# A change to a kernel

A Trainium2 kernel in raw Bass. Each change is traced through the code before it is run; then its result is given, and at the end why.

## The inputs

From the reference program:

~~~python
D_MODEL = 1024
BATCH = 1
SEQ = 256
DEPTH = 1
D_MIX = D_MODEL
D_A = D_MIX // 2
D_B = D_MIX - D_A
A_GROUPS = 8
A_GROUP_DIM = D_A // A_GROUPS
CHUNK = 128
B_HEADS = 8
HEAD_DIM = D_B // B_HEADS
DILATED_BRANCHES = ((128, 1), (512, 4), (2048, 16))
ROPE_THETA = 10000.0
D_IN = 2 * D_A + 3 * D_B
N_KEYS = 128
N_EXPERTS = N_KEYS * N_KEYS
PEER_HEADS = 8
PEER_TOPK = 16
D_KEY = 256
PEER_TOKEN_BLOCK = 128
EPS = 1e-6
DEPTH_2 = 2
CHUNK_2 = 64
QBLOCK = 128
HEAD_DIM_2 = 64
HEADS_A = 8
HEADS_B = 8
WIDTH_A = HEADS_A * HEAD_DIM_2
WIDTH_B = HEADS_B * HEAD_DIM_2
D_MIX_2 = WIDTH_A + WIDTH_B
IDX_HEADS = 8
IDX_DIM = 64
TOPK_MAX = 256
N_BUCKETS = 32
MAX_DISTANCE = 128
ALPHA = (2.0 * DEPTH_2) ** 0.25
DN_BETA = (8.0 * DEPTH_2) ** -0.25
LN_EPS = 1e-5
SPLIT_SIZES = (WIDTH_A, WIDTH_A, WIDTH_A, WIDTH_A,
               WIDTH_B, WIDTH_B, WIDTH_B, WIDTH_B,
               IDX_HEADS * IDX_DIM, IDX_DIM, IDX_HEADS)
N_IN = int(sum(SPLIT_SIZES))
def setup_inputs(seed=0):
    out = dict(first_inputs(seed))
    for name, value in second_inputs(seed + 1).items():
        if name != "x":
            out[name + "_2"] = value
    return out
def setup_inputs(seed=0):
    import zlib
    import numpy as np
    out = dict(_drawn_inputs(seed))
    spreads = {}
    factors = {'ln_v_g': 3.63,
     'ln_v_b': 3.498,
     'b_spatial': 3.227,
     'out_norm_a_g': 3.397,
     'out_norm_b_g': 3.49,
     'norm2_g': 3.085,
     'final_norm_g': 2.819,
     'rel_bias_2': 6.848}
    for name, (base, spread) in spreads.items():
        noise = np.random.default_rng([zlib.crc32(name.encode()), seed]).standard_normal(out[name].shape)
        drawn = base * np.exp(spread * noise) if base else spread * noise
        out[name] = __import__('jax').numpy.asarray(drawn.astype(out[name].dtype))
    for name, factor in factors.items():
        out[name] = (out[name] * factor).astype(out[name].dtype)
    return out
~~~

## The kernel

This version passes the check below. Parts that the changes do not touch are left out, as marked.

~~~python
import math
from contextlib import ExitStack
import numpy as np
import concourse.bass as bass
from concourse import mybir
F32 = mybir.dt.float32
F32R = mybir.dt.float32r
F16 = mybir.dt.float16
U32 = mybir.dt.uint32
ALU = mybir.AluOpType
ACT = mybir.ActivationFunctionType
AX = mybir.AxisListType
P = 128
T = 256
NB = T // P
D = 1024
KC = D // P
HD = 64
NH = 8
NK = 128
TOPK = 16
LAYERS = 2
EPS = 1e-6
LN_EPS = 1e-5
SCALE = HD ** -0.5
ALPHA = (2.0 * LAYERS) ** 0.25
BIG = 1e30
GONE = 3e38
SLOTS = 3
UNIT = 1024
TD = 224
TS = T - TD
HP_END = 2 * TD + TS
U_AHEAD = 74
BEFORE_PICKS = 45
PICKS_MOVED = 55
STAGE = 15
QUADS = TD // 4
AMID = NK - U_AHEAD
FIRST_AMID = 1
DOWN_TURNS = 20
GATE_PARTS = 2
GATE_SCALE = 2.0 ** 14
CLOCK_TURNS = (18, 8)
HOTS_BY_VECTOR = 2
IDX_TOPK = 64
N_PICK = IDX_TOPK // 8
BUCKETS = 32
SPAN = 2 * T
TABLE = NH * SPAN
def constants():
# ... lines 52 to 63 left out
    parts["iota"] = np.tile(np.arange(P), (P, 1))
# ... lines 65 to 80 left out
    where, at = {}, 0
# ... lines 82 to 85 left out
EARLY = 2 * NB * HD + NB * T + SPAN
U_IN = 0
U_OUT = U_IN + 20
U_QUERY = U_OUT + 8
U_PEER1 = U_QUERY + 16
U_AMID = U_PEER1 + U_AHEAD
U_DOWN = U_PEER1 + NK
U_LAYER = U_DOWN + NK
UNITS_PER_LAYER = 9 * 4 + 1 + 8
U_KI = [U_LAYER + layer * UNITS_PER_LAYER + 4 for layer in range(LAYERS)]
TURN_AT = 6 * DOWN_TURNS + 2
FOLD_AT = TURN_AT + 2
PARTS = 3
FIRST_CHUNKS = [4, 5, 6, 7, 0, 1, 2, 3]
FIRST_COLUMN = [7, 6, 0, 2, 3, 4, 1, 5]
GATE_BANKS, UP_BANKS = (2, 0), (3, 1)
GROUPS = P // TS
GATHERS = NK // GROUPS
GATHER_SLOTS = 3
FIRST_ADDED = 6
G_OUT, G_QUERY, G_LAYER, G_PER_LAYER = 5, 7, 11, 12
FIRST_GROUPS = ["q", "k", "v", "v_a", "u_a"]
FIRST_COLUMNS = (2, 3, 4, 1, 0)
def first_plan():
    before = {3: [("relative", 0)], 10: [("turned", 0)], 11: [("scores", 0)], 13: [("scores", 1), ("exps", 0)],
              15: [("probs", 0), ("exps", 1)], 16: [("values", 0), ("moments_v", 0)],
              17: [("probs", 1), ("root_v", 0), ("center_v", 0)], 18: [("values", 1), ("scale_v", 0)]}
    steps = []
    for n in range(4 * len(FIRST_GROUPS)):
        steps += before.get(n, []) + [("unit", n)]
        if n % 4 == 3:
            steps.append(("out", n // 4))
    return steps
OUT_ORDER = [(0, 2), (0, 3), (1, 2), (1, 3), (0, 0), (0, 1), (1, 0), (1, 1)]
OUT_WHOLE = len(OUT_ORDER) - SLOTS
LAYER_OUT = [(0, 0), (0, 1), (1, 0), (0, 2), (0, 3), (1, 1), (1, 2), (1, 3)]
LAYER_WHOLE = len(LAYER_OUT) - SLOTS
LAST_UNIT = 36
LAYER_GROUPS = ["qI", "kI", "qA", "kA", "qB", "kB", "vB", "vA", "gA", "gB"]
def layer_plan():
    before = {6: [("turn_w", 0)], 7: [("index", 0), ("top", 0)], 9: [("index", 1)], 10: [("bias", 0)],
              14: [("stick_z", 0)], 15: [("stick_z", 1)], 16: [("top", 1), ("stick_exp", 0)], 17: [("stick_exp", 1)],
              18: [("stick_ln", 0)], 19: [("stick_ln", 1)],
              20: [("stick_sp", 0), ("stick_sp", 1)], 21: [("tail", 0)], 22: [("tail", 1)],
              23: [("tail_exp", 0), ("scores", 0)], 24: [("tail_exp", 1)], 25: [("exps", 0)],
              27: [("probs", 0), ("bias", 1)], 28: [("values", 0)], 29: [("scores", 1)],
# ... lines 132 to 134 left out
        for part in range(1 if name == "kI" else 4):
# ... lines 136 to 139 left out
def amid_after(quad):
    if quad == QUADS - 1:
        return AMID - 1
    j = quad - FIRST_AMID
    return j if 0 <= j < AMID - 1 else None
def finished_before(quad):
    return min(max(0, quad - FIRST_AMID - 1), AMID - 1)
def gated_before(j):
    return TD if j == AMID - 1 else 4 * min(FIRST_AMID + j + 2, QUADS)
def added_after(col):
    when = [FIRST_ADDED + 18 * k // 5 for k in range(GATHERS)]
    return when.index(col) if col in when else None
def units_through(g):
    if g < G_OUT:
        return U_IN + 4 * (g + 1)
    if g < G_QUERY:
        return U_OUT + 4 * (g - G_OUT + 1)
    if g < G_LAYER:
        return U_QUERY + 4 * (g - G_QUERY + 1)
    layer, j = divmod(g - G_LAYER, G_PER_LAYER)
    return U_LAYER + layer * UNITS_PER_LAYER + (4 if j == 0 else 4 * j + 1)
def seat(h):
    return (h % 2) * (NH // 2) + h // 2
def program(nc, x, consts, cols, rows, wsT, bsT, skT, w_in, w_out, w_query, exp_u, exp_v, w2, w2_ki, w2_wi, w_out2,
            lng2, rel_bias, scratch, skewed, x_kept, out):
    where, _ = constants()
    with ExitStack() as ctx:
        sb = lambda name, shape, dt=F32: ctx.enter_context(nc.sbuf_tensor(name, shape, dt))
        psum = lambda name, shape: ctx.enter_context(nc.psum_tensor(name, shape, F32))
        sem = lambda name: ctx.enter_context(nc.semaphore(name))
        def home(first):
            n = (first - (nc.sbuf_base + 31) // 32 * 32) % 512
            if n:
                sb(f"gap{nc.sbuf_base}", [P, n // 4])
        flat = sb("H", [P, NK * T])
        H = flat[:, 0:NK * TD].rearrange("p (a t) -> p a t", t=TD)
# ... lines 176 to 178 left out
        def const(name):
            first, n = where[name]
            return cst_early[:, first:first + n] if first < EARLY else cst[:, first - EARLY:first - EARLY + n]
        ident, iota, suffix, ones = const("ident"), const("iota"), const("suffix"), const("ones")
# ... lines 183 to 186 left out
        X = sb("X", [P, NB, D])
        home(192)
        XTh = sb("XTh", [P, KC, T], F32R)
        XTl = sb("XTl", [P, KC, T], F32R)
        gain = sb("gain", [P, 4, KC])
        RB = sb("RB", [P, T])
        GF = sb("GF", [KC, P])
# ... lines 194 to 197 left out
        ringh = sb("ringh", [P, SLOTS, UNIT], F32R)
        ringl = sb("ringl", [P, SLOTS, UNIT], F32R)
        stat = sb("stat", [P, NB, 16])
        bn = sb("bn", [P, NB, 2, 6])
        nmax = sb("nmax", [P, NB, NH])
        lsum = sb("lsum", [P, NB, NH])
        rsum = sb("rsum", [P, NB, NH])
        PICKT = sb("PICKT", [P, 3, T])
        gs = sb("gs", [P, NB, 2, NH])
        home(192)
        HP = sb("HP", [P, PARTS, 512], F32R)
        WI = sb("WI", [P, NB, NH])
        zeros = sb("zeros", [P, P])
        primer = sb("primer", [P, 1])
        m8 = sb("m8", [P, 8])
        GP = sb("GP", [P, GATE_PARTS, T], F16)
        ln_eps = sb("ln_eps", [P, 1])
        at = [0]
        def place(n):
            v = flat[:, at[0]:at[0] + n]
            at[0] += n
            assert at[0] <= NK * T
            return v
        XN = place(2048).rearrange("p (b d) -> p b d", b=NB)
        SM = place(2048).rearrange("p (h s) -> p h s", h=NH)
        PT = place(2048).rearrange("p (h k t) -> p h k t", h=NH, k=NB)
        MIX = place(2048).rearrange("p (b d) -> p b d", b=NB)
        shared_end = at[0]
        keysT = place(2 * NK).rearrange("p (a k) -> p a k", a=2)
        UA = place(1024).rearrange("p (b d) -> p b d", b=NB)
        VA = place(1024).rearrange("p (b d) -> p b d", b=NB)
        ATT = place(1024).rearrange("p (b d) -> p b d", b=NB)
        VV = place(1024).rearrange("p (b d) -> p b d", b=NB)
        QK = place(2048).rearrange("p (b d) -> p b d", b=NB)
        QKT = place(2048).rearrange("p (c t) -> p c t", c=KC)
        WST = place(1024).rearrange("p (g q) -> p g q", g=NH)
        LV = place(1024)
        LVG, LVB = LV[:, 0:512], LV[:, 512:1024]
        ROT = place(1024).rearrange("p (n d) -> p n d", n=2)
# ... lines 237 to 241 left out
        FIRST_HOT = halves[:, 0:2 * 4 * P].rearrange("p (s n e) -> p s n e", s=2, n=4)
        GATED_HOT = halves[:, 2 * 4 * P:2 * 4 * P * (1 + GATE_PARTS)].rearrange("p (s n a e) -> p s n a e", s=2, n=4, a=GATE_PARTS)
        at[0] = 60 * TD
        QT = place(4096).rearrange("p (n t) -> p n t", n=2 * NH)
        SS = place(4096).rearrange("p (b n k) -> p b n k", b=NB, n=2 * NH)
        WK = place(4096).rearrange("p (b n k) -> p b n k", b=NB, n=2 * NH)
        CAND = WK.rearrange("p b n k -> p (b n k)").rearrange("p (b h k) -> p b h k", b=NB, h=NH)
        V16 = place(512).rearrange("p (b n k) -> p b n k", b=NB, n=2 * NH)
        IX = place(512).bitcast(U32).rearrange("p (b n k) -> p b n k", b=NB, n=2 * NH)
        IXF = place(512).rearrange("p (b n k) -> p b n k", b=NB, n=2 * NH)
        SC = place(256).rearrange("p (b h k) -> p b h k", b=NB, h=NH)
        CI = place(256).bitcast(U32).rearrange("p (b h k) -> p b h k", b=NB, h=NH)
        CH = IX.rearrange("p b (a h) k -> p a b h k", a=2)
        PICK = place(768).rearrange("p (a b n) -> p a b n", a=3, b=NB)
        CWK = QT.rearrange("p n t -> p (n t)").rearrange("p (b h k) -> p b h k", b=NB, h=NH)
        assert at[0] <= NK * TD
        at[0] = NK * TD
        GATHERED = [place(D) for _ in range(GATHER_SLOTS)]
        ACC = place(D)
        TAIL = ACC[:, 0:2 * STAGE * TS].rearrange("p (s c t) -> p s c t", s=2, c=STAGE)
        EF, E = GATHERED[1][:, 0:P], GATHERED[2].bitcast(U32)[:, 0:2 * P].rearrange("p (a n) -> p a n", a=2)
        IDX = RB[:, 0:64].bitcast(U32).rearrange("p (a n) -> p a n", a=2)
        ZD, GQ, GA, SEL = (RB[:, 32 * n:32 * n + 32] for n in range(2, 6))
        tail_h = nc.dram_tensor("tail_h", (P, NK * TS), F32, kind="Internal").ap()
        at[0] = shared_end
        FT = [place(1024).rearrange("p (c t) -> p c t", c=4) for _ in range(5)]
        QIT, QAT, KAT, QBT, KBT = FT
        KW, KD = place(256), PICKT[:, 2, :]
        TM = [place(1024).rearrange("p (b d) -> p b d", b=NB) for _ in range(4)]
        VAT, GAT, VBT, GBT = TM
        GATE_A, GATE_B = (g.rearrange("p b d -> p (b d)").rearrange("p (c t) -> p c t", c=4) for g in (GAT, GBT))
        MIXT = MIX.rearrange("p b d -> p (b d)").rearrange("p (c t) -> p c t", c=KC)
        Z = place(3072).rearrange("p (h q) -> p h q", h=NH)
        SP_ = place(3072).rearrange("p (h q) -> p h q", h=NH)
        EA = place(3072).rearrange("p (h q) -> p h q", h=NH)
        BT = place(3072).rearrange("p (h c) -> p h c", h=NH)
        BM = XN.rearrange("p b d -> p (b d)").rearrange("p (h s) -> p h s", h=NH)
        SCO = place(768).rearrange("p (n s) -> p n s", n=3)
        MASK = PICKT[:, 0:NB, :]
        FG = SM.rearrange("p h s -> p (h s)")[:, 0:D]
        LNW = place(2048)
        LNG, LNB = LNW[:, 0:D], LNW[:, D:2 * D]
        XTF = XN.rearrange("p b d -> p (b d)").rearrange("p (c t) -> p c t", c=KC)
        W4 = psum("W4", [P, 4, 512])
        A4 = psum("A4", [P, 4, 512])
        IOTA, TG = A4[:, 0, 0:P], A4[:, 2:4, 0:T]
        CF = W4[:, 3, :].rearrange("p (a b h k) -> p a b h k", a=2, b=NB, h=NH)
        EQ = A4[:, :, :].rearrange("p b n -> p (b n)").rearrange("p (h k j) -> p h k j", h=NH, k=TOPK)
        SECOND = A4[:, 0, 0:P].rearrange("p (h k) -> p h k", h=NH)
        W8 = W4[:, :, :].rearrange("p b (c t) -> p (b c) t", c=2)
        A8 = A4[:, :, :].rearrange("p b (c t) -> p (b c) t", c=2)
        DOWN = [W4[:, 0, :], W4[:, 1, :], W4[:, 2, :], W4[:, 3, :], A4[:, 2, :], A4[:, 3, :], A4[:, 0, :], A4[:, 1, :]]
# ... lines 294 to 304 left out
        tr_done, tr_act, tr_dve = sem("tr_done"), sem("tr_act"), sem("tr_dve")
# ... lines 306 to 316 left out
        h_final, xt_kept, v_done, v_back, end_gain = (sem(n) for n in ("h_final", "xt_kept", "v_done", "v_back", "end_gain"))
# ... lines 318 to 335 left out
        hi_done, lo_done, tr_lo = sem("hi_done"), sem("lo_done"), sem("tr_lo")
# ... lines 337 to 340 left out
        hh_done, hl_done = sem("hh_done"), sem("hl_done")
# ... lines 342 to 346 left out
            def load(src):
                u = unit[0]
                if u >= SLOTS:
                    sp.wait_ge(lo_done, u - SLOTS + 1)
                sp.dma_start(ring[:, u % SLOTS, :], src).then_inc(slot_in[u % SLOTS], 16)
                unit[0] += 1
# ... lines 353 to 403 left out
            def split_low(u):
                slot = u % SLOTS
                pool.wait_ge(hi_done, u + 1)
                pool.tensor_tensor(ringl[:, slot, :], ring[:, slot, :], ringh[:, slot, :].bitcast(F32), ALU.subtract)\
                    .then_inc(lo_done, 1)
# ... lines 409 to 436 left out
            def gather_rows(g):
                pool.indirect_dma_start(GATHERED[g % GATHER_SLOTS], None, exp_v.rearrange("a b d -> (a b) d"),
                                        bass.IndirectOffsetOnAxis(IDX[:, 0, g:g + 1], axis=0))\
                    .then_inc(gath_in[g % GATHER_SLOTS], 16)
            def gather_kept(g):
                pool.indirect_dma_start(ZD[:, g:g + 1], None, bass.AP(tail_h.tensor, 0, [[1, P * NK * TS], [1, 1]]),
                                        bass.IndirectOffsetOnAxis(IDX[:, 1, g:g + 1], axis=0))\
                    .then_inc(zd_in[g % GATHER_SLOTS], 16)
# ... lines 445 to 471 left out
        def _(pe):
            unit = [0]
            grp = [0]
            def used(ins):
                ins.then_inc(unit_used, 1)
                unit[0] += 1
            def product(dst, stationary, moving, start, stop):
                passes = ((0, 0), (0, 1), (1, 0))
                for n, (a, b) in enumerate(passes):
                    last = pe.matmul(dst, stationary[a], moving[b], start=start and n == 0, stop=stop and n == 2,
                                     skip_group_check=True)
                return last
            def begin_group():
                g = grp[0]
                if g >= 2:
                    pe.wait_ge(grp_free[g % 2], 2 * (g // 2))
                return 2 * (g % 2)
            def end_group():
                grp[0] += 1
# ... lines 491 to 505 left out
            def unit_cols(b0, j, first=None, final=None):
                first, final = j == 0 if first is None else first, j == 3 if final is None else final
                u = unit[0]
                wh, wl = (a[:, u % SLOTS, :].rearrange("p (k n) -> p k n", k=2) for a in (ringh, ringl))
                chunks = [(kk, m) for kk in range(2) for m in range(4)]
                pe.wait_ge(hi_done, u + 1)
                for kk, m in chunks:
                    k, f = 2 * j + kk, slice(m * P, (m + 1) * P)
                    pe.matmul(A8[:, 2 * b0 + m, :], wh[:, kk, f], XTh[:, k, :], start=first and kk == 0 and m % 2 == 0, stop=False,
                              skip_group_check=True)
                    pe.matmul(A8[:, 2 * b0 + m, :], wh[:, kk, f], XTl[:, k, :], start=False, stop=False,
                              skip_group_check=True)
                pe.wait_ge(lo_done, u + 1)
                for kk, m in chunks:
                    k, f = 2 * j + kk, slice(m * P, (m + 1) * P)
                    last = pe.matmul(A8[:, 2 * b0 + m, :], wl[:, kk, f], XTh[:, k, :], start=False,
                                     stop=final and kk == 1 and m % 2 == 1, skip_group_check=True)
                used(last)
            def group_rows(n=None):
                b0 = begin_group()
                for j in range(4):
                    if n is not None:
                        split_chunks(n, j)
                    unit_rows(b0, j)
                end_group()
            def group_cols(n=None):
                b0 = begin_group()
                for j in range(4):
                    if n is not None:
                        split_chunks(n, j)
                    unit_cols(b0, j)
                end_group()
            def keep_clock(spare, src, n):
                for c in range(n):
                    pe.transpose(spare, src[:, (c % KC) * P:(c % KC + 1) * P], ident)
            def transpose_pass(src, ready, before, spare=None):
                for tb in range(NB):
                    pe.wait_ge(ready, before + tb + 1)
                    for c in range(KC):
                        last = pe.transpose(W8[:, c, tb * P:(tb + 1) * P], src[:, tb, c * P:(c + 1) * P], ident)
                        if tb == NB - 1 and c % 2:
                            last.then_inc(tr_done, 1)
                    if spare is not None:
                        keep_clock(spare, src[:, 0, :], CLOCK_TURNS[tb])
            def split_chunks(n, j):
                pe.wait_ge(tr_lo, 4 * n + j + 1)
# ... lines 552 to 608 left out
            def turn_half(half, ready, before):
                for tb in range(NB):
                    pe.wait_ge(ready, before + tb + 1)
                    for c in range(4 * half, 4 * half + 4):
                        last = pe.transpose(W8[:, c, tb * P:(tb + 1) * P], MIX[:, tb, c * P:(c + 1) * P], ident)
                        if tb == NB - 1 and c % 2:
                            last.then_inc(tr_done, 1)
# ... lines 616 to 637 left out
            for n, (half, j) in enumerate(OUT_ORDER[:OUT_WHOLE]):
# ... lines 639 to 641 left out
                if n in (0, 2):
                    pe.wait_ge(grp_free[(G_OUT + half) % 2], 2 * ((G_OUT + half) // 2))
                pe.wait_ge(tr_lo, 4 + (j - 2) % 4 + 1)
                for tb in range(NB):
                    last = rows_part(U_OUT + n, 2 * ((G_OUT + half) % 2), j, tb, n in (0, 2), False)
                used(last)
            for tb in range(NB):
                for n, (half, j) in enumerate(OUT_ORDER[OUT_WHOLE:], OUT_WHOLE):
                    pe.wait_ge(tr_lo, 4 + (j - 2) % 4 + 1)
                    last = rows_part(U_OUT + n, 2 * ((G_OUT + half) % 2), j, tb, False, j == 1)
                    if tb == NB - 1:
# ... lines 653 to 669 left out
            def up_part(slot, dst, chunks):
                for k in chunks:
                    f = slice(k * P, (k + 1) * P)
                    last = product(dst, (ringh[:, slot, f], ringl[:, slot, f]), (XTh[:, k, :], XTl[:, k, :]),
                                   k == 0, k == KC - 1)
                return last
            def up(slot, bank):
                up_part(slot, W4[:, bank, 0:T], range(KC)).then_inc(unit_used, 1)
            def down_chunks(slot, part, chunks, first=False, final=False):
                for m in chunks:
                    f = slice(m * P, (m + 1) * P)
                    if first and m == UP_BANKS[(AMID - 1) % 2]:
                        pe.wait_ge(col_done, AMID)
                    pe.matmul(DOWN[m][:, 0:2 * TD], ringh[:, slot, f], HP[:, part, 0:2 * TD], start=first, stop=False,
                              skip_group_check=True)
                    last = pe.matmul(DOWN[m][:, TD:HP_END], ringl[:, slot, f], HP[:, part, TD:HP_END], start=False, stop=final,
                                     skip_group_check=True)
                    if final and m in FIRST_CHUNKS[1:-1:2]:
                        last.then_inc(pair_done, 1)
                return last
            def down(slot, part, first=False):
                down_chunks(slot, part, FIRST_COLUMN if first else range(KC), first).then_inc(unit_used, 1)
            def ahead(i, s):
                pe.wait_ge(lo_done, SLOTS * i + (U_PEER1 + s + 1))
                pe.wait_ge(u_gelu, SLOTS * i + (s + 1))
                up((U_PEER1 + s) % SLOTS, s)
# ... lines 696 to 706 left out
            pe.wait_ge(end_gain, 16)
            pe.transpose(A8[:, 4, 0:KC], GF[:], ident[0:KC, 0:KC]).then_inc(end_turned, 1)
            for col in range(U_AHEAD - SLOTS, U_AHEAD):
                ahead(col // SLOTS, col % SLOTS)
# ... lines 711 to 731 left out
            pe.wait_ge(lo_done, U_DOWN + 1)
            pe.wait_ge(hl_done, 1)
            down(U_DOWN % SLOTS, 0, first=True)
            pe.wait_ge(lo_done, U_DOWN + 2)
            pe.wait_ge(hl_done, 2)
            down((U_DOWN + 1) % SLOTS, 1)
            with pe.Fori(0, DOWN_TURNS) as i:
                for n in range(2, 8):
                    pe.wait_ge(lo_done, 6 * i + (U_DOWN + n + 1))
                    pe.wait_ge(hl_done, 6 * i + (n + 1))
                    down((U_DOWN + n) % SLOTS, n % PARTS)
            for n in range(6 * DOWN_TURNS + 2, NK):
                pe.wait_ge(lo_done, U_DOWN + n + 1)
                pe.wait_ge(hl_done, n + 1)
                slot, part = (U_DOWN + n) % SLOTS, n % PARTS
                if n < NK - 2:
                    down(slot, part)
                elif n == NK - 2:
                    down_chunks(slot, part, FIRST_CHUNKS[0:2])
                    pe.wait_ge(lo_done, U_LAYER)
                    pe.wait_ge(hl_done, NK)
                    down_chunks((U_DOWN + NK - 1) % SLOTS, (NK - 1) % PARTS, FIRST_CHUNKS[0:2], final=True)
                    down_chunks(slot, part, FIRST_CHUNKS[2:]).then_inc(unit_used, 1)
                else:
                    down_chunks(slot, part, FIRST_CHUNKS[2:], final=True).then_inc(unit_used, 1)
                if n == TURN_AT:
                    pe.wait_ge(x_in, 32)
                    for c in range(KC):
                        for tb in range(NB):
                            pe.matmul(DOWN[c][:, TD + tb * P:TD + (tb + 1) * P], X[:, tb, c * P:(c + 1) * P], ident,
                                      start=False, stop=False, skip_group_check=True)
                if n == FOLD_AT:
                    pe.wait_ge(gath_used, GATHERS)
                    for c in range(KC):
                        pe.matmul(DOWN[c][:, 2 * TD:HP_END], ACC[:, c * P:(c + 1) * P], SEL, start=False, stop=False,
                                  skip_group_check=True)
            unit[0] = U_LAYER
            grp[0] = G_LAYER
            for layer in range(LAYERS):
                if layer:
                    for tb in range(NB):
# ... lines 773 to 780 left out
                def product_out(name):
                    g = g0 + LAYER_GROUPS.index(name)
                    pe.wait_ge(grp_free[g % 2], 2 * (g // 2 + 1))
                for step, arg in layer_plan():
                    r = NB * (layer + 1) + (arg if step in ("scores", "probs", "values") else 0)
                    keys = P * (arg + 1) if step in ("index", "scores") else 0
                    if step == "unit":
                        n, j, part = arg
                        if part == 0:
                            b0 = begin_group()
                            if layer == 0 and j < 2:
                                pe.wait_ge(v_done, 4 * (j + 1))
                            if layer == 0 and LAYER_GROUPS[j] == "kI":
                                pe.wait_ge(rb_ready, 1)
                        if j == 0:
                            split_chunks(3 + 2 * layer, part)
                        if LAYER_GROUPS[j] == "kI":
                            u = unit[0]
# ... lines 799 to 807 left out
                                last = pe.matmul(A4[:, b0, 0:T], wl[:, k, :], XTh[:, k, :], start=False, stop=k == KC - 1,
                                                 skip_group_check=True)
                            used(last)
                        elif layer == 0 and j == 0:
                            unit_cols(b0, FIRST_CHUNKS[2 * part] // 2, part == 0, part == 3)
                            if part == 0:
                                pe.wait_ge(v_done, KC)
                                for tb in range(NB):
                                    for c in range(KC):
                                        last = pe.transpose(W4[:, 2 * tb + c // 4, (c % 4) * P:(c % 4 + 1) * P],
                                                            XTF[:, c, tb * P:(tb + 1) * P], ident)
                                    last.then_inc(v_back, 1)
                            if part == 2:
# ... lines 821 to 933 left out
        def _(act):
            steps = [0]
            squares = [0]
            def step(ins):
                ins.then_inc(act_step, 1)
                steps[0] += 1
                act.wait_ge(act_step, steps[0])
            def rms(tb, src, junk, width, slot):
                step(act.activation(junk, src, ACT.Square, accum_out=stat[:, tb, slot:slot + 1]))
                step(act.activation(stat[:, tb, slot + 1:slot + 2], stat[:, tb, slot:slot + 1], ACT.Copy,
                                    scale=1.0 / width, bias=EPS))
                act.activation(stat[:, tb, slot + 2:slot + 3], stat[:, tb, slot + 1:slot + 2], ACT.Sqrt)\
                    .then_inc(sqrt_done, 1)
            split = [0]
            def split_high(end):
                for u in range(split[0], end):
                    act.wait_ge(slot_in[u % SLOTS], 16 * (u // SLOTS + 1))
                    if u >= SLOTS:
                        act.wait_ge(unit_used, u - SLOTS + 1)
                    if u in U_KI:
                        act.wait_ge(late_in, 32)
                        raw = ring[:, u % SLOTS, :].rearrange("p (k n) -> p k n", k=KC)
                        act.activation(raw[:, :, HD:HD + NH], w_idx[:, U_KI.index(u), :, :], ACT.Copy).then_inc(wi_set, 1)
                        act.wait_ge(wi_set, U_KI.index(u) + 1)
                    act.activation(ringh[:, u % SLOTS, :], ring[:, u % SLOTS, :], ACT.Copy).then_inc(hi_done, 1)
                split[0] = end
            def group_done(g):
                split_high(units_through(g) + 2)
                act.wait_ge(unit_used, units_through(g))
            def transposed_high(n, g, chunks=range(KC), seen=0):
                for at, c in enumerate(chunks, seen):
                    act.wait_ge(tr_done, KC // 2 * n + at // 2 + 1)
                    scale = 1.0 if g is None else gain[:, g, c:c + 1]
                    act.activation(XTh[:, c, :], W8[:, c, :], ACT.Copy, scale=scale).then_inc(tr_act, 1)
# ... lines 968 to 1029 left out
            for tb in range(NB):
# ... lines 1031 to 1033 left out
                step(act.activation(XN[:, tb, 0:512], X[:, tb, 0:512], ACT.Square, accum_out=stat[:, tb, 0:1]))
                act.activation(stat[:, tb, 7:8], stat[:, tb, 0:1], ACT.Copy, scale=1.0 / D, bias=EPS).then_inc(half_sq, 1)
                act.wait_ge(grp_free[(G_OUT + 1) % 2], 2 * ((G_OUT + 1) // 2) + tb + 1)
                act.activation(XN[:, tb, 512:1024], X[:, tb, 512:1024], ACT.Square, accum_out=stat[:, tb, 4:5])\
# ... lines 1038 to 1050 left out
            for tb in range(NB):
                act.wait_ge(keys_done, tb + 1)
                act.activation(SS[:, tb, 0:8, :].rearrange("p n k -> p (n k)"),
                               (W4, A4)[tb][:, 0:2, :].rearrange("p a b -> p (a b)"), ACT.Copy).then_inc(keys_act, 1)
            act.nop().then_inc(u_gelu, SLOTS)
            step(act.activation(primer[:, 0:1], zeros[:, 0:1], ACT.Gelu_apprx_tanh))
            def ahead_high(col):
                u = U_PEER1 + col + SLOTS
                act.wait_ge(slot_in[u % SLOTS], 16 * (u // SLOTS + 1))
                act.activation(ringh[:, u % SLOTS, :], ring[:, u % SLOTS, :], ACT.Copy).then_inc(hi_done, 1)
            def tail_gelu(col, src):
                n, c = divmod(col, STAGE)
                if c == 0 and n >= 2:
                    act.wait_ge(tail_out[n % 2], 16 * (n // 2))
                act.activation(TAIL[:, n % 2, c, :], src[:, TD:T], ACT.Gelu_apprx_tanh).then_inc(tail_set, 1)
            def keep_tail(n):
                cols = min(STAGE, NK - n * STAGE)
                act.wait_ge(tail_set, n * STAGE + cols)
                act.dma_start(tail_h[:, n * STAGE * TS:(n * STAGE + cols) * TS],
                              TAIL[:, n % 2, 0:cols, :].rearrange("p c t -> p (c t)")).then_inc(tail_out[n % 2], 16)
            def ahead_gelu(col):
                tail_gelu(col, W4[:, col % SLOTS, :])
                act.activation(H[:, col, :], W4[:, col % SLOTS, 0:TD], ACT.Gelu_apprx_tanh).then_inc(u_gelu, 1)
            def ahead(col):
                act.wait_ge(unit_used, U_PEER1 + col + 1)
                ahead_high(col)
                if col and col % STAGE == 0:
                    keep_tail(col // STAGE - 1)
                ahead_gelu(col)
            act.activation(HP[:, :, 2 * TD:HP_END], zeros[:, 0:TS].unsqueeze(1).broadcast_to([P, PARTS, TS]), ACT.Copy)
            for col in range(BEFORE_PICKS):
                ahead(col)
            for tb in range(NB):
                act.wait_ge(gmax_ready, tb + 1)
                act.activation(PICK[:, 2, tb, :], PICK[:, 2, tb, :], ACT.Exp).then_inc(gexp_done, 1)
            for col in range(BEFORE_PICKS, U_AHEAD - SLOTS):
                ahead(col)
                q = col - PICKS_MOVED
                if 0 <= q < GROUPS:
                    act.wait_ge(idx_set, 1)
                    act.dma_start(IDX[q * TS:(q + 1) * TS, :, :], E[P - TS:P, :, q * GATHERS:(q + 1) * GATHERS]).then_inc(idx_in, 16)
                    act.wait_ge(pick_ready, NB)
                    act.dma_start(GQ[q * TS:(q + 1) * TS, :], PICK[P - TS:P, 2, 1, q * GATHERS:(q + 1) * GATHERS])\
# ... lines 1094 to 1097 left out
            act.wait_ge(end_turned, 1)
            act.activation(gain[:, 3, :], A8[:, 4, 0:KC], ACT.Copy).then_inc(end_kept, 1)
            act.wait_ge(rest_in, 16)
            act.wait_ge(pickT_ready, 1)
            act.activation(IOTA, iota, ACT.Copy).then_inc(iota_set, 1)
            def last_hots(quad):
                for n in range(HOTS_BY_VECTOR, 4):
                    tt = 4 * quad + n
                    act.activation(FIRST_HOT[:, quad % 2, n, :], iota, ACT.Abs, scale=-1.0, bias=PICKT[:, 0, tt:tt + 1])\
                        .then_inc(hot_abs, 1)
                act.wait_ge(hot_abs, (4 - HOTS_BY_VECTOR) * (quad + 1))
                hot = FIRST_HOT[:, quad % 2, HOTS_BY_VECTOR:4, :]
                act.activation(hot, hot, ACT.Relu, scale=-1.0, bias=1.0).then_inc(hot_act, 1)
            def copy_gates(quad):
                c = U_AHEAD + finished_before(quad)
                act.wait_ge(gate_dve, quad + 3)
                act.activation(H[:, c:NK, 4 * quad:4 * quad + 4],
                               W4[:, GATE_BANKS[quad % 2], :].rearrange("p (t e) -> p e t", t=4)[:, c:NK, :],
                               ACT.Copy, scale=1.0 / GATE_SCALE).then_inc(gate_act, 1)
            act.nop().then_inc(gate_act, 2)
            act.wait_ge(x_saved, 16)
            def column_high(col, part):
                act.wait_ge(h_final, col + 1)
                act.activation(HP[:, part, TD:2 * TD], H[:, bass.ds(col, 1), :].rearrange("p a t -> p (a t)"), ACT.Copy)\
                    .then_inc(hh_done, 1)
            def next_high(unit, slot_count, slot):
                act.wait_ge(unit_used, unit)
                act.wait_ge(slot_in[slot], slot_count)
                act.activation(ringh[:, slot, :], ring[:, slot, :], ACT.Copy).then_inc(hi_done, 1)
# ... lines 1127 to 1164 left out
                    column_high(6 * i + (n + PARTS), n % PARTS)
                    next_high(6 * i + (U_DOWN + n + 1), 32 * i + 16 * (u // SLOTS + 1), u % SLOTS)
            step(act.activation(primer[:, 0:1], zeros[:, 0:1], ACT.Sqrt))
            for n in range(6 * DOWN_TURNS, NK - 1):
                u = U_DOWN + n + SLOTS
                act.wait_ge(unit_used, U_DOWN + n + 1)
                if n == TURN_AT:
                    act.wait_ge(hl_done, -(-KC * T // TD))
                    act.activation(XTF[:, :, TD:T], zeros[:, 0:TS].unsqueeze(1).broadcast_to([P, KC, TS]), ACT.Copy)
                if n + PARTS < NK:
                    column_high(n + PARTS, n % PARTS)
                next_high(U_DOWN + n + 1, 16 * (u // SLOTS + 1), u % SLOTS)
            split[0] = U_LAYER + SLOTS - 1
            act.wait_ge(end_kept, 1)
            for p in range(KC // 2 + 1):
                if p < KC // 2 - 1:
                    act.wait_ge(pair_done, p + 1)
                elif p == KC // 2 - 1:
                    act.wait_ge(unit_used, U_LAYER)
                high = range(2) if p == 0 else range(2 * p - 2, 2 * p) if p > 1 else ()
                for c in FIRST_CHUNKS[2 * p:2 * p + 2]:
                    act.activation(XTF[:, c, 0:TD], DOWN[c][:, 0:TD], ACT.Copy).then_inc(xt_kept, 1)
                for at in high:
                    c = FIRST_CHUNKS[at]
                    act.wait_ge(v_done, at + 1)
                    act.activation(XTh[:, c, :], XTF[:, c, :], ACT.Copy, scale=gain[:, 3, c:c + 1]).then_inc(tr_act, 1)
                if p == KC // 2 - 1:
                    split_high(U_LAYER + SLOTS)
            for tb in range(NB):
                act.wait_ge(v_back, tb + 1)
                rms(tb, W4[:, 2 * tb:2 * tb + 2, :].rearrange("p a b -> p (a b)"), MIX[:, tb, :], D, 0)
            for layer in range(LAYERS):
                g0 = G_LAYER + G_PER_LAYER * layer
                if layer:
# ... lines 1199 to 1201 left out
                def mix_high(chunks):
                    for c in chunks:
                        if c < KC // 2:
                            act.wait_ge(stick_out, NB * layer + c // 2 + 1)
                        else:
                            act.wait_ge(mix_ready, NB * (layer + 1))
                        act.activation(XTh[:, c, :], MIXT[:, c, :], ACT.Copy).then_inc(tr_act, 1)
                for step_name, arg in layer_plan():
                    r = NB * (layer + 1) + (arg if step_name in ("exps", "probs") else 0)
                    if step_name == "unit":
                        split_high(U_LAYER + UNITS_PER_LAYER * layer + arg[0] + SLOTS)
                        if arg[0] == LAST_UNIT:
                            act.wait_ge(unit_used, U_LAYER + UNITS_PER_LAYER * layer + LAST_UNIT)
                            mix_high(range(4))
                        if layer == 0 and arg[0] == 2:
                            act.wait_ge(rb_done, 1)
                            act.activation(RB[:, :], A4[:, 0, 0:T], ACT.Copy).then_inc(rb_ready, 1)
                    elif step_name == "out":
                        name, g = LAYER_GROUPS[arg], g0 + arg
                        act.wait_ge(unit_used, units_through(g))
                        if name == "kI":
                            if layer:
                                act.activation(KW, A4[:, 2 * (g % 2), 0:T], ACT.Copy).then_inc(grp_free[g % 2], 1)
                            act.wait_ge(grp_free[g % 2], 2 * (g // 2) + 1)
                            act.dma_start(KD[HD:P, :], KW[0:HD, :]).then_inc(kd_in, 16)
                        elif layer == 0 and name[0] in "qk":
                            pass
                        elif name[0] in "qkg":
                            for b in range(2):
# ... lines 1231 to 1233 left out
                                act.activation(destination[name][:, 2 * b:2 * b + 2, :], A8[:, c, :],
                                               ACT.Silu if name[0] == "g" else ACT.Copy).then_inc(grp_free[g % 2], 1)
                        else:
                            for tb in range(NB):
# ... lines 1238 to 1284 left out
        def _(dve):
            steps = [0]
            roots = [0]
            def step(ins):
                ins.then_inc(dve_step, 1)
                steps[0] += 1
                dve.wait_ge(dve_step, steps[0])
            def inverse_root(tb, slot):
                roots[0] += 1
                dve.wait_ge(sqrt_done, roots[0])
                step(dve.reciprocal(stat[:, tb, slot + 3:slot + 4], stat[:, tb, slot + 2:slot + 3]))
                return stat[:, tb, slot + 3:slot + 4]
            def transposed_low(n, g, chunks=range(KC)):
                for at, c in enumerate(chunks):
                    dve.wait_ge(tr_act, high_seen[0] + 2 * (at // 2) + 2)
                    scale = 1.0 if g is None else gain[:, g, c:c + 1]
                    ins = dve.scalar_tensor_tensor(out=XTl[:, c, :], in0=W8[:, c, :], scalar=scale,
                                                   in1=XTh[:, c, :].bitcast(F32), op0=ALU.mult, op1=ALU.subtract)
                    if c % 2:
                        ins.then_inc(tr_lo, 1)
                high_seen[0] += len(chunks)
# ... lines 1306 to 1496 left out
            def hots(quad):
                first, s = 4 * quad, quad % 2
                for n in range(4):
                    tt = slice(first + n, first + n + 1)
                    dve.scalar_tensor_tensor(out=GATED_HOT[:, s, n, :, :],
                                             in0=IOTA.unsqueeze(1).broadcast_to([P, GATE_PARTS, P]), scalar=PICKT[:, 1, tt],
                                             in1=GP[:, :, tt].broadcast_to([P, GATE_PARTS, P]),
                                             op0=ALU.is_equal, op1=ALU.mult)
                k = HOTS_BY_VECTOR
                dve.tensor_tensor(FIRST_HOT[:, s, 0:k, :], IOTA.unsqueeze(1).broadcast_to([P, k, P]),
                                  PICKT[:, 0, first:first + k].unsqueeze(2).broadcast_to([P, k, P]), ALU.is_equal)\
                    .then_inc(hot_ready, 1)
            def apply_gates(quad):
                c = U_AHEAD + finished_before(quad)
                if c > U_AHEAD:
                    dve.wait_ge(col_done, c - U_AHEAD)
                h = H[:, 0:c, 4 * quad:4 * quad + 4]
                dve.scalar_tensor_tensor(out=h, in0=W4[:, GATE_BANKS[quad % 2], :].rearrange("p (t e) -> p e t", t=4)[:, 0:c, :],
                                         scalar=1.0 / GATE_SCALE, in1=h, op0=ALU.mult, op1=ALU.mult).then_inc(gate_dve, 1)
            def finish_amid(j):
                col, gated = U_AHEAD + j, gated_before(j)
                dve.wait_ge(amid_gelu, j + 1)
                if gated < TD:
                    dve.wait_ge(rest_gelu, j + 1)
                dve.wait_ge(gate_act, 2 + gated // 4)
                dve.tensor_tensor(H[:, col, 0:gated], TG[:, j % 2, 0:gated], H[:, col, 0:gated], ALU.mult)\
                    .then_inc(col_done, 1)
# ... lines 1524 to 1535 left out
            def next_low(unit, slot):
                dve.wait_ge(hi_done, unit)
                dve.tensor_tensor(ringl[:, slot, :], ring[:, slot, :], ringh[:, slot, :].bitcast(F32), ALU.subtract)\
                    .then_inc(lo_done, 1)
            def column_low(col, part):
                dve.wait_ge(hh_done, col + 1)
                dve.tensor_tensor(HP[:, part, 0:TD], H[:, col, :], HP[:, part, TD:2 * TD].bitcast(F32), ALU.subtract)\
                    .then_inc(hl_done, 1)
            def add_gathered(g):
                dve.wait_ge(gath_in[g % GATHER_SLOTS], 16 * (g // GATHER_SLOTS + 1))
# ... lines 1546 to 1553 left out
                if g == 0:
                    dve.tensor_scalar(ACC, rows_in, gate, None, ALU.mult).then_inc(gath_used, 1)
                else:
                    dve.scalar_tensor_tensor(out=ACC, in0=rows_in, scalar=gate, in1=ACC, op0=ALU.mult, op1=ALU.add)\
# ... lines 1558 to 1573 left out
                if added_after(n) is not None:
                    add_gathered(added_after(n))
            dve.wait_ge(end_kept, 1)
            def first_low(chunks):
                for at, c in enumerate(chunks):
                    dve.wait_ge(tr_act, high_seen[0] + at + 1)
                    ins = dve.scalar_tensor_tensor(out=XTl[:, c, :], in0=XTF[:, c, :], scalar=gain[:, 3, c:c + 1],
                                                   in1=XTh[:, c, :].bitcast(F32), op0=ALU.mult, op1=ALU.subtract)
                    if c % 2:
                        ins.then_inc(tr_lo, 1)
                high_seen[0] += len(chunks)
            for p in range(KC // 2 + 1):
                for at in range(2 * p, min(2 * p + 2, KC)):
                    c = FIRST_CHUNKS[at]
                    dve.wait_ge(xt_kept, at + 1)
                    dve.tensor_tensor(XTF[:, c, :], DOWN[c][:, TD:HP_END], XTF[:, c, :], ALU.add).then_inc(v_done, 1)
                if p == 0:
                    first_low(FIRST_CHUNKS[0:2])
                elif p > 1:
                    first_low(FIRST_CHUNKS[2 * p - 2:2 * p])
            next_low(U_LAYER + 2, (U_LAYER + 1) % SLOTS)
            for tb in range(NB):
                r = inverse_root(tb, 0)
                dve.nop().then_inc(r_ready, 1)
            dve.wait_ge(ln_in, 32)
            for tb in range(NB):
# ... lines 1600 to 1603 left out
            for layer in range(LAYERS):
# ... lines 1605 to 1608 left out
                def mix_low(chunks):
                    for at, c in enumerate(chunks):
                        dve.wait_ge(tr_act, high_seen[0] + at + 1)
                        ins = dve.tensor_tensor(XTl[:, c, :], MIXT[:, c, :], XTh[:, c, :].bitcast(F32), ALU.subtract)
                        if c % 2:
                            ins.then_inc(tr_lo, 1)
                    high_seen[0] += len(chunks)
                for step_name, arg in layer_plan():
# ... lines 1617 to 1732 left out
                def add_half(tb, half):
                    g = g0 + 10 + half
                    c = slice(half * 512, (half + 1) * 512)
                    dve.scalar_tensor_tensor(out=X[:, tb, c], in0=X[:, tb, c], scalar=ALPHA,
                                             in1=A4[:, 2 * (g % 2) + tb, :], op0=ALU.mult, op1=ALU.add,
                                             accum_out=stat[:, tb, 8 + half:9 + half]).then_inc(grp_free[g % 2], 1)
                for tb in range(NB):
                    add_half(tb, 0)
                def finish(tb, half):
                    c = slice(half * 512, (half + 1) * 512)
                    dve.scalar_tensor_tensor(out=X[:, tb, c], in0=XN[:, tb, c], scalar=stat[:, tb, 6:7], in1=LNB[:, c],
                                             op0=ALU.mult, op1=ALU.add).then_inc(layer_x, 1)
# ... lines 1745 to 1764 left out
def _groups(w, n):
    return w.reshape(4, 2, P, n, 512).transpose(3, 0, 2, 1, 4).reshape(n, 4, P, UNIT)
def kernel(**inputs):
# ... lines 1768 to 1799 left out
    for name, v in host.items():
        arrays[name] = _np.ascontiguousarray(v)
        args[name] = nc.dram_tensor(name, v.shape, _mybir.dt.from_np(v.dtype), kind="ExternalInput").ap()
    scratch = nc.dram_tensor("scratch", (NH, SPAN), _mybir.dt.float32, kind="Internal").ap()
    skewed = nc.dram_tensor("skewed", (P, TABLE + 1), _mybir.dt.float32, kind="Internal").ap()
    x_kept = nc.dram_tensor("x_kept", (T, D), _mybir.dt.float32, kind="Internal").ap()
    out = nc.dram_tensor("out", (1, T, D), _mybir.dt.float32, kind="ExternalOutput").ap()
# ... lines 1807 to 1810 left out
~~~

## The check

Each version is built for the chip and then run in the instruction-level simulator with its race detector on. The run must end, and the outputs must be finite and agree with the reference within bounds. A version can fail by a data race, a semaphore race, a deadlock, NaN or inf, wrong values, a read of memory that it has not written, or a refusal by the build. The simulator fills memory that was never written with NaN and refuses most reads of bytes that still belong to an earlier tile. The race detector takes semaphore waits and drains, with what follows from them, as order. Queue order serves between TensorE's matmuls and transposes, except in the row-tile case below; on another engine it does not order a compute instruction's write after an earlier compute instruction's read, whatever the distance. It also counts as data races, when nothing orders them, two engines on one PSUM bank and 32-partition quadrant, reads included; two matmuls from different row tiles of one tiling mode into one bank and quadrant; and two Pool instructions in which different Q7 cores both read or both write the same 16 partitions, the cores being counted from each operand's start partition. A wait on an engine's compute instruction covers its earlier compute instructions. Most reads of SBUF or PSUM bytes last written under another tensor's name are refused, padding included.

## Change 1, to the kernel above

~~~diff
--- before.py
+++ after.py
@@ -30,7 +30,6 @@
 UNIT = 1024
 TD = 224
 TS = T - TD
-HP_END = 2 * TD + TS
 U_AHEAD = 74
 BEFORE_PICKS = 45
 PICKS_MOVED = 55
@@ -205,7 +204,7 @@
         PICKT = sb("PICKT", [P, 3, T])
         gs = sb("gs", [P, NB, 2, NH])
         home(192)
-        HP = sb("HP", [P, PARTS, 512], F32R)
+        HP = sb("HP", [P, PARTS, 2 * TD], F32R)
         WI = sb("WI", [P, NB, NH])
         zeros = sb("zeros", [P, P])
         primer = sb("primer", [P, 1])
@@ -680,10 +679,8 @@
                     f = slice(m * P, (m + 1) * P)
                     if first and m == UP_BANKS[(AMID - 1) % 2]:
                         pe.wait_ge(col_done, AMID)
-                    pe.matmul(DOWN[m][:, 0:2 * TD], ringh[:, slot, f], HP[:, part, 0:2 * TD], start=first, stop=False,
-                              skip_group_check=True)
-                    last = pe.matmul(DOWN[m][:, TD:HP_END], ringl[:, slot, f], HP[:, part, TD:HP_END], start=False, stop=final,
-                                     skip_group_check=True)
+                    last = product(DOWN[m][:, 0:TD], (ringh[:, slot, f], ringl[:, slot, f]),
+                                   (HP[:, part, TD:2 * TD], HP[:, part, 0:TD]), first, final)
                     if final and m in FIRST_CHUNKS[1:-1:2]:
                         last.then_inc(pair_done, 1)
                 return last
@@ -758,12 +755,12 @@
                     pe.wait_ge(x_in, 32)
                     for c in range(KC):
                         for tb in range(NB):
-                            pe.matmul(DOWN[c][:, TD + tb * P:TD + (tb + 1) * P], X[:, tb, c * P:(c + 1) * P], ident,
+                            pe.matmul(DOWN[c][:, tb * P:(tb + 1) * P], X[:, tb, c * P:(c + 1) * P], ident,
                                       start=False, stop=False, skip_group_check=True)
                 if n == FOLD_AT:
                     pe.wait_ge(gath_used, GATHERS)
                     for c in range(KC):
-                        pe.matmul(DOWN[c][:, 2 * TD:HP_END], ACC[:, c * P:(c + 1) * P], SEL, start=False, stop=False,
+                        pe.matmul(DOWN[c][:, TD:T], ACC[:, c * P:(c + 1) * P], SEL, start=False, stop=False,
                                   skip_group_check=True)
             unit[0] = U_LAYER
             grp[0] = G_LAYER
@@ -789,7 +786,8 @@
                         if part == 0:
                             b0 = begin_group()
                             if layer == 0 and j < 2:
-                                pe.wait_ge(v_done, 4 * (j + 1))
+                                pe.wait_ge(v_done, j + 1)
+                                pe.wait_ge(xt_kept, j + 1)
                             if layer == 0 and LAYER_GROUPS[j] == "kI":
                                 pe.wait_ge(rb_ready, 1)
                         if j == 0:
@@ -811,7 +809,9 @@
                         elif layer == 0 and j == 0:
                             unit_cols(b0, FIRST_CHUNKS[2 * part] // 2, part == 0, part == 3)
                             if part == 0:
-                                pe.wait_ge(v_done, KC)
+                                split_chunks(3, 3)
+                                pe.wait_ge(v_done, KC // 2)
+                                pe.wait_ge(xt_kept, KC // 2)
                                 for tb in range(NB):
                                     for c in range(KC):
                                         last = pe.transpose(W4[:, 2 * tb + c // 4, (c % 4) * P:(c % 4 + 1) * P],
@@ -1077,7 +1077,6 @@
                 if col and col % STAGE == 0:
                     keep_tail(col // STAGE - 1)
                 ahead_gelu(col)
-            act.activation(HP[:, :, 2 * TD:HP_END], zeros[:, 0:TS].unsqueeze(1).broadcast_to([P, PARTS, TS]), ACT.Copy)
             for col in range(BEFORE_PICKS):
                 ahead(col)
             for tb in range(NB):
@@ -1168,28 +1167,21 @@
             for n in range(6 * DOWN_TURNS, NK - 1):
                 u = U_DOWN + n + SLOTS
                 act.wait_ge(unit_used, U_DOWN + n + 1)
-                if n == TURN_AT:
-                    act.wait_ge(hl_done, -(-KC * T // TD))
-                    act.activation(XTF[:, :, TD:T], zeros[:, 0:TS].unsqueeze(1).broadcast_to([P, KC, TS]), ACT.Copy)
                 if n + PARTS < NK:
                     column_high(n + PARTS, n % PARTS)
                 next_high(U_DOWN + n + 1, 16 * (u // SLOTS + 1), u % SLOTS)
             split[0] = U_LAYER + SLOTS - 1
             act.wait_ge(end_kept, 1)
-            for p in range(KC // 2 + 1):
+            for p in range(KC // 2):
                 if p < KC // 2 - 1:
                     act.wait_ge(pair_done, p + 1)
-                elif p == KC // 2 - 1:
+                else:
                     act.wait_ge(unit_used, U_LAYER)
-                high = range(2) if p == 0 else range(2 * p - 2, 2 * p) if p > 1 else ()
                 for c in FIRST_CHUNKS[2 * p:2 * p + 2]:
-                    act.activation(XTF[:, c, 0:TD], DOWN[c][:, 0:TD], ACT.Copy).then_inc(xt_kept, 1)
-                for at in high:
-                    c = FIRST_CHUNKS[at]
-                    act.wait_ge(v_done, at + 1)
-                    act.activation(XTh[:, c, :], XTF[:, c, :], ACT.Copy, scale=gain[:, 3, c:c + 1]).then_inc(tr_act, 1)
-                if p == KC // 2 - 1:
-                    split_high(U_LAYER + SLOTS)
+                    act.activation(XTh[:, c, :], DOWN[c][:, 0:T], ACT.Copy, scale=gain[:, 3, c:c + 1]).then_inc(tr_act, 1)
+                c = FIRST_CHUNKS[2 * p + 1]
+                act.activation(XTF[:, c, :], DOWN[c][:, 0:T], ACT.Copy).then_inc(xt_kept, 1)
+            split_high(U_LAYER + SLOTS)
             for tb in range(NB):
                 act.wait_ge(v_back, tb + 1)
                 rms(tb, W4[:, 2 * tb:2 * tb + 2, :].rearrange("p a b -> p (a b)"), MIX[:, tb, :], D, 0)
@@ -1577,20 +1569,15 @@
             def first_low(chunks):
                 for at, c in enumerate(chunks):
                     dve.wait_ge(tr_act, high_seen[0] + at + 1)
-                    ins = dve.scalar_tensor_tensor(out=XTl[:, c, :], in0=XTF[:, c, :], scalar=gain[:, 3, c:c + 1],
+                    ins = dve.scalar_tensor_tensor(out=XTl[:, c, :], in0=DOWN[c][:, 0:T], scalar=gain[:, 3, c:c + 1],
                                                    in1=XTh[:, c, :].bitcast(F32), op0=ALU.mult, op1=ALU.subtract)
                     if c % 2:
                         ins.then_inc(tr_lo, 1)
                 high_seen[0] += len(chunks)
-            for p in range(KC // 2 + 1):
-                for at in range(2 * p, min(2 * p + 2, KC)):
-                    c = FIRST_CHUNKS[at]
-                    dve.wait_ge(xt_kept, at + 1)
-                    dve.tensor_tensor(XTF[:, c, :], DOWN[c][:, TD:HP_END], XTF[:, c, :], ALU.add).then_inc(v_done, 1)
-                if p == 0:
-                    first_low(FIRST_CHUNKS[0:2])
-                elif p > 1:
-                    first_low(FIRST_CHUNKS[2 * p - 2:2 * p])
+            for p in range(KC // 2):
+                first_low(FIRST_CHUNKS[2 * p:2 * p + 2])
+                c = FIRST_CHUNKS[2 * p]
+                dve.tensor_copy(XTF[:, c, :], DOWN[c][:, 0:T]).then_inc(v_done, 1)
             next_low(U_LAYER + 2, (U_LAYER + 1) % SLOTS)
             for tb in range(NB):
                 r = inverse_root(tb, 0)
~~~

### Trace

1. Hunks, in order.
- `HP_END` is removed; every printed use goes with it.
- `HP` shrinks to `[P, PARTS, 448]` F32R.
- `down_chunks`: three-pass `product` into `DOWN[m][:, 0:224]`.
- `TURN_AT` matmuls move to columns 0:128 and 128:256 of `DOWN[c]`.
- `FOLD_AT` matmul moves to columns 224:256.
- PE group start waits: `v_done >= j+1`, `xt_kept >= j+1`.
- PE before the `XTF` transposes: `tr_lo`, `v_done >= 4`, `xt_kept >= 4`.
- ACT: zero fill of the `HP` tail removed.
- ACT: zero fill of `XTF[:, :, TD:T]` and its `hl_done` wait removed. The new loop reads `DOWN[c][:, 0:T]` into `XTh` (`tr_act`) twice, then the odd chunk into `XTF` (`xt_kept`).
- DVE: `first_low` now reads `DOWN[c]` in PSUM; the even chunk is copied to `XTF` (`v_done`).

2. Arithmetic of `product`. The passes are (ringh, `HP[TD:2TD]`), (ringh, `HP[0:TD]`), (ringl, `HP[TD:2TD]`). `column_high` writes the high part to `TD:2*TD` and `column_low` writes the low part to `0:TD`, so the sum is hi·hi + hi·lo + lo·hi. Both halves lie inside 448 columns and are written before `hl_done`. Nothing reads the removed tail now.

3. Are columns 224:256 defined without a start? `start=first` falls on the first pass of the first column, for each m, and each `DOWN[m]` is a whole bank. The Trainium skill, "PSUM — Partial Sum Buffer", states that such a matmul clears the written bits over the whole bank, and that a later matmul without the flag overwrites where the bit is clear. At n = 122 (`TURN_AT`), tb = 1 adds on 128:224 and overwrites 224:256. At n = 124 the fold adds on 224:256. TensorE matmuls run in order, so the values for tokens 224..255 are x plus the gathered sum.

4. Banks and PE order at the end. `FIRST_CHUNKS = [4,5,6,7,0,1,2,3]`. Chunks 4, 5, 6, 7 are A4 banks 2, 3, 0, 1, and chunks 0..3 are W4 banks 0..3. `FIRST_CHUNKS[1:-1:2]` = [5, 7, 1], so `pair_done` reaches 1, 2, 3 after the final writes of pairs (4,5), (6,7), (0,1). The last pair is covered by `unit_used >= U_LAYER` = 300. ACT's reads follow PE's writes; DVE follows through `tr_act`.

5. ACT stream, p = 0, with `tr_act` counted from base B = `high_seen[0]`:
- a1: `XTh[4]` from `DOWN[4]`, B+1.
- a2: `XTh[5]` from `DOWN[5]`, B+2.
- a3: `act.activation(XTF[:, c, :], DOWN[c][:, 0:T], ACT.Copy).then_inc(xt_kept, 1)` with c = `FIRST_CHUNKS[1]` = 5, reading A4 bank 3.

6. DVE stream, p = 0:
- d1: waits `tr_act >= B+1`, reads `DOWN[4]` (A4 bank 2). ACT's only read of bank 2 is a1, which that wait covers.
- d2: waits `tr_act >= B+2`, reads `DOWN[5][:, 0:T]` (A4 bank 3), increments `tr_lo`.
- d3: `tensor_copy(XTF[4], DOWN[4])`, bank 2, after d1's wait.

7. Is a3 ordered with d2? Both read A4 bank 3 on all 128 partitions. The wait of d2 is met by a2, and a3 comes after a2 on ACT, so the wait does not cover it. The old `dve.wait_ge(xt_kept, at + 1)` was removed, and no DVE line in the new loop waits on `xt_kept`. In the other direction, a3 has no wait on `tr_lo` or `v_done`; the old `act.wait_ge(v_done, at + 1)` is gone too. The only ACT wait in the trip is `pair_done`, from PE. The completion of a2 releases d2 at the moment ACT goes on to a3. The same skill page warns that a ScalarE read against a VectorE read on one bank and quadrant is a collision, and the check counts it as a data race, reads included. Neither instruction is ordered before the other.

8. Remaining trips. p = 1: a3 and d2 both read `DOWN[7]`, A4 bank 1. p = 2: `DOWN[1]`, W4 bank 1. p = 3: `DOWN[3]`, W4 bank 3. The same unordered pair appears four times, with no dependence on data. Even chunks (6, 0, 2) are read by ACT once, before the `tr_act` increment DVE waits on.

9. The removed `hl_done` wait. `XTF` aliases `XN`, `flat[:, 0:2048]`, which is H columns 0..9; ceil(2048/224) = 10 agrees. Do the new `XTF` writes follow the reads of those columns? ACT waits `pair_done >= 1`, raised after PE's `wait_ge(hl_done, NK)`, and `column_low` itself waits `hh_done`. All H reads therefore precede a1, and DVE's d3 follows a1 through `tr_act`. All 256 columns of every chunk are written, the even chunks by DVE and the odd by ACT, so the zero fill is not missed.

10. Overwrite of `XTh` and `XTl`. Their earlier PE readers (`up`) come before the down loop on TensorE, so `pair_done` covers them.

11. New PE waits. Group `G_LAYER` = 11 gives `b0 = 2`, A4 banks 2, 3, which are chunks 4, 5. `v_done >= 1` is d3 and covers d1 and d2; `xt_kept >= 1` is a3 and covers a1 and a2. For j = 1, group 12 gives `b0 = 0`, chunks 6, 7, with both counts at 2. The transposes into W4 wait for both counts at 4, the last PSUM reads of each engine. Totals are 4 and 4, so the waits are reachable.

12. `tr_lo` count. Each pair gives one increment (`c % 2`), four in all as before. `split_chunks(3, 3)` waits for 16 = 12 + 4, the value the loop already uses for part 3. It depends on ACT's p = 3, which needs `unit_used >= 300`, already raised. `split_high(U_LAYER + SLOTS)` handles u = 302 and waits `unit_used >= 300`, after the loop. Unit 300 needs `hi_done >= 301` and `lo_done >= 301`; `next_high` in the loop above gives the first, and the low split is in lines left out and unchanged. No cycle shows.

13. Legality. `first_low` has one PSUM tensor input (`in0`), an SBUF `in1` and an SBUF scalar, the form of `transposed_low`. The `tensor_copy` is PSUM to SBUF in fp32. Each matmul output is 224 columns within one bank. SBUF use falls.

14. Weighing. Values, written bits, counts and space hold in steps 2–4 and 9–13. Steps 7–8 give a ScalarE read and a VectorE read of one PSUM bank with no semaphore between them, on every schedule. It is first met at p = 0 on A4 bank 3 (`DOWN[5]`). The forecast is a data race reported as a PSUM bank conflict.

Verdict before the run: it fails with a data race (chance of passing: 4 in 100).

### Result

The version failed with a data race.

~~~text
PsumBankConflict: PSUM bank conflict (core 0): DVE READ(A4) and the earlier Activation READ(A4) both use PSUM bank 7, partitions 0-31, and nothing orders them: the earlier instruction is Activation instruction #1081 and engine DVE is only synchronized with Activation instructions through #1080.
Prior Instruction I-8986 : ACT Activation out=[dt.float32@H_set+1280:[[32768, 128], [1, 256]]] in=[dt.float32@A4_set+1536:[[2048, 128], [1, 256]], 0, 1, 0] func=ActivationFunctionType.Copy  update:S[xt_kept]++1
Current Instruction I-11407 : DVE TensorScalarPtr wait:S[tr_act]>=28 out=[dt.float32r@XTl_set+1280:[[2048, 128], [1, 256]]] in=[dt.float32@A4_set+1536:[[2048, 128], [1, 256]], dt.float32@gain_set+29:[[32, 128], [1, 1]], dt.float32@XTh_set+1280:[[2048, 128], [1, 256]]] op0=AluOpType.mult reverse0=False op1=AluOpType.subtract reverse1=False apply_transpose=False is_tensor_scalar_addr=False is_scalar_tensor_tensor=True is_tensor_tensor_scan=False negate_second_output=False  update:S[tr_lo]++1
~~~

## Trying a fix

Step 7 found it: ACT #1081, the `xt_kept` copy of chunk 5 (A4+1536, PSUM bank 7), against the DVE read incrementing `tr_lo`, whose `tr_act>=28` reaches only #1080. DVE must wait for `xt_kept` before each odd chunk, with `v_done` still last.

~~~diff
--- before.py
+++ after.py
@@ -1576,5 +1576,7 @@
                 high_seen[0] += len(chunks)
             for p in range(KC // 2):
-                first_low(FIRST_CHUNKS[2 * p:2 * p + 2])
+                first_low(FIRST_CHUNKS[2 * p:2 * p + 1])
+                dve.wait_ge(xt_kept, p + 1)
+                first_low(FIRST_CHUNKS[2 * p + 1:2 * p + 2])
                 c = FIRST_CHUNKS[2 * p]
                 dve.tensor_copy(XTF[:, c, :], DOWN[c][:, 0:T]).then_inc(v_done, 1)
~~~

Each odd-chunk VectorE read now follows ScalarE's second read of that bank, in all four trips. ScalarE waits on nothing from VectorE there, so no cycle arises. `high_seen` still grows by two per trip, `tr_lo` by one, and `v_done` still covers both low parts for the PE waits. The remaining risk is a second fault in the new PSUM reads or the shifted buffers that the race hid. Chance of passing: 88 in 100.

The patched version passed the check.

The run confirms that waiting for `xt_kept` before each odd `first_low` call removes the reported race and that the check meets no second fault; the patched version was not run on a chip. It cures the fault and keeps the change, giving up the overlap of the odd chunk's ScalarE copy with VectorE's read. The printed loop needs no other mend: ScalarE reads each even bank once, before `tr_act`.

## Why change 1 failed

The check's rule decides the case: two engines on one PSUM bank and quadrant need an order, reads included. In the earlier kernel `dve.wait_ge(xt_kept, at + 1)` put ScalarE's only read of the bank before VectorE's. A chip would be exposed too (not run): the Trainium skill, "PSUM — Partial Sum Buffer", reports that overlapping ScalarE and VectorE reads there raise `PSUM_COLLISION` and mostly return wrong data.

The trace in hindsight. Step 7 decided it, and the message names its pair. Step 13 is wrong in one number: only the `product` outputs are 224 columns wide, while the `TURN_AT` matmuls write 128 columns and the `FOLD_AT` matmul writes 32; each still lies within one bank. Step 12 rested on left-out lines for the low split of unit 300 and for the base 12 of `tr_lo`; the patched version leaves both counts as they were and passed. The other three pairs of step 8 were not reported; the patch orders them too, since its wait stands in every trip. The patched version keeps the lines of steps 2–4 and 9–11 and passed, so the check met no fault in those lines.

To carry over. When a change makes two engines access the same PSUM bank and 32-partition quadrant, list every read and write there by each engine, and check that semaphore waits or drains, with what follows from them, order each cross-engine pair, a read against a read included. A wait met by one instruction does not by itself cover a later access to that bank on the same engine.
